# A change to a kernel

A Trainium2 kernel in raw Bass. Each change is traced through the code before it is run; then its result is given, and at the end why.

## The inputs

From the reference program:

~~~python
D_MODEL = 1024
BATCH = 1
SEQ = 512
DEPTH = 1
DEC_BATCH = 8
DEC_SEQ = 4
PAST_LEN = 4096
PAGE_SIZE = 128
RET_HEADS = 4
RET_QK_DIM = D_MODEL // 8
RET_V_DIM = D_MODEL // 4
RET_CHUNK = 128
RET_THETA = 10000.0
RET_QK = RET_HEADS * RET_QK_DIM
RET_V = RET_HEADS * RET_V_DIM
ATT_GROUPS = ((128, 1), (512, 4), (2048, 16))
N_GROUPS = 3
ATT_HEADS = 4
ATT_HEAD_DIM = 64
ROPE_DIM = ATT_HEAD_DIM // 4
ROPE_THETA = 500000.0
BAND_BLOCK = 128
ATT_W = N_GROUPS * ATT_HEADS * ATT_HEAD_DIM
ATT_OUT = ATT_HEADS * ATT_HEAD_DIM
D_FF = 2816
CONV_W = 3
EPS = 1e-6
IN_WIDTHS = (RET_QK, RET_QK, RET_V, RET_V, ATT_W, ATT_W, ATT_W, D_MODEL, D_MODEL)
D_IN = 2 * RET_QK + 2 * RET_V + 3 * ATT_W + 2 * D_MODEL
kernel_name = 'hybrid_retention_dilated_attn_convffn_step'
F32 = jnp.float32
_drawn_inputs = setup_inputs
def setup_inputs(seed: int = 0) -> dict:
    key = jax.random.key(seed)
    ks = jax.random.split(key, 24)
    nrm = jax.random.normal
    L = DEPTH
    def gain(k):
        return 1.0 + 0.02 * nrm(k, (L, D_MODEL), F32)
    def win_len(w):
        return min(w, PAST_LEN)
    return {
        'x_prompt': nrm(ks[0], (BATCH, SEQ, D_MODEL), F32),
        'x_sample': nrm(ks[1], (DEC_BATCH, DEC_SEQ, D_MODEL), F32),
        'cache_kv_g0': nrm(ks[2], (L, DEC_BATCH, win_len(ATT_GROUPS[0][0]), 2, ATT_HEADS, ATT_HEAD_DIM), F32),
        'cache_kv_g1': nrm(ks[3], (L, DEC_BATCH, win_len(ATT_GROUPS[1][0]), 2, ATT_HEADS, ATT_HEAD_DIM), F32),
        'cache_kv_g2': nrm(ks[4], (L, DEC_BATCH, win_len(ATT_GROUPS[2][0]), 2, ATT_HEADS, ATT_HEAD_DIM), F32),
        'state_ret': 0.5 * nrm(ks[5], (L, DEC_BATCH, RET_HEADS, RET_QK_DIM, RET_V_DIM), F32),
        'state_conv': nrm(ks[6], (L, DEC_BATCH, CONV_W - 1, 2 * D_FF), F32),
        'norm_mix_pre': gain(ks[7]),
        'w_in': nrm(ks[8], (L, D_MODEL, D_IN), F32) * D_MODEL ** -0.5,
        'w_branch_ret': nrm(ks[9], (L, RET_V, D_MODEL), F32) * RET_V ** -0.5,
        'w_branch_attn': nrm(ks[10], (L, ATT_OUT, D_MODEL), F32) * ATT_OUT ** -0.5,
        'w_out': nrm(ks[11], (L, D_MODEL, D_MODEL), F32) * D_MODEL ** -0.5,
        'norm_mix_post': gain(ks[12]),
        'norm_ffn_pre': gain(ks[13]),
        'w_ffn_up': nrm(ks[14], (L, D_MODEL, 2 * D_FF), F32) * D_MODEL ** -0.5,
        'conv_w': nrm(ks[15], (L, CONV_W, 2 * D_FF), F32) * CONV_W ** -0.5,
        'conv_b': 0.02 * nrm(ks[16], (L, 2 * D_FF), F32),
        'w_ffn_down': nrm(ks[17], (L, D_FF, D_MODEL), F32) * D_FF ** -0.5,
        'norm_ffn_post': gain(ks[18]),
    }
def setup_inputs(seed=0):
    import zlib
    import numpy as np
    out = dict(_drawn_inputs(seed))
    spreads = {}
    factors = {'norm_mix_post': 3.51, 'norm_ffn_pre': 2.754, 'conv_b': 3.427, 'norm_ffn_post': 5.004}
    for name, (base, spread) in spreads.items():
        noise = np.random.default_rng([zlib.crc32(name.encode()), seed]).standard_normal(out[name].shape)
        drawn = base * np.exp(spread * noise) if base else spread * noise
        out[name] = __import__('jax').numpy.asarray(drawn.astype(out[name].dtype))
    for name, factor in factors.items():
        out[name] = (out[name] * factor).astype(out[name].dtype)
    return out
~~~

## The kernel

This version passes the check below. Parts that the changes do not touch are left out, as marked.

~~~python
import itertools
import math
from contextlib import ExitStack
import numpy as np
import concourse.bass as bass
from concourse import mybir
D = 1024
KT = D // 128
SEQ = 512
NB = 8
DT = 4
TS = NB * DT
NTOK = SEQ + TS
HALF = NTOK // 2
TILES = 5
PAST = 4096
RH, DK, DV, CHUNK = 4, 128, 256, 128
GROUPS = ((128, 1), (512, 4), (2048, 16))
NG, AH, HD = 3, 4, 64
# ... lines 20 to 23 left out
NEG = -1e30
S_RET, S_ATT, S_RG, S_GB, S_GA, S_BA = 0, 16, 34, 42, 58, 66
S_OUT = S_BA + 2
# ... lines 27 to 29 left out
BA_W = 256
BLOCKS = ([(S_RET + 4 * n, 4, 2, 512) for n in range(4)] + [(S_ATT + 4 * n, 4, 2, 512) for n in range(4)]
          + [(S_ATT + 16, 2, 4, 256)]
          + [(S_OUT + 4 * n, 4, 2, 512) for n in range(2)] + [(S_DN + 11 * n, 11, 2, 512) for n in range(2)])
# ... lines 34 to 39 stand in the diff
def rows(i):
    return 128 if i < 4 else TS
# ... lines 42 to 54 left out
def psum_uses():
    order = []
    for i in range(TILES):
        for half in range(2):
# ... lines 59 to 61 left out
    for c in range(4):
        order.append((("S", c), 5))
# ... lines 64 to 72 stand in the diff
        order += [(("pt", n - 1, e), 6 + e) for e in range(2)]
# ... lines 74 to 80 left out
        for half in range(2):
# ... lines 82 to 95 left out
    out, at = {}, 0
# ... lines 97 to 156 left out
GAMMA_CHUNK = [float(x) for x in np.exp(log_decay() * CHUNK)]
GAMMA_STEP = [float(x) for x in np.exp(log_decay() * DT)]
def build_layer(nc, a, o):
    F, R = mybir.dt.float32, mybir.dt.float32r
# ... lines 161 to 163 left out
    def sb(name, at, shape, dt=F):
        return nc.alloc_sbuf_tensor_at(name, shape, dt, offset=base + 4 * at)
    T1h = sb("T1h", 0, [128, KT, NTOK], R)
    T1l = sb("T1l", 4352, [128, KT, NTOK], R)
    T1s = sb("T1s", 8704, [128, KT, TS])
# ... lines 169 to 180 left out
    ss_r, rt_r, rs_r = (col(16 + 20 * k, 20) for k in range(3))
    mx = col(76, 8).rearrange("p (a b) -> p a b", a=2)
    nm, den, rden = col(84, 2), col(86, 2), col(88, 2)
    ss_n, rt_n, rs_n = (col(90 + 15 * k, 15) for k in range(3))
# ... lines 185 to 187 left out
    X = (STAT + 144 + 7) // 8 * 8
    ATT = X + 17168
# ... lines 190 to 193 left out
    QT = X + 2304
# ... lines 195 to 197 left out
    V0 = QT + 6912
    vt = sb("v", V0, [128, 4, D])
    vs = sb("v_s", V0 + 4096, [128, D])
# ... lines 201 to 203 left out
    akT = sb("akT", ATT + 3264, [128, 6, NTOK])
# ... lines 205 to 211 left out
    at = SCR
# ... lines 213 to 221 left out
    S0 = sb("S0", at, [128, 4, 2, DV]); at += 2048
    qm = sb("qm", at, [128, 2, NB, 32]); at += 512
# ... lines 224 to 235 left out
    at = SCR
# ... lines 237 to 240 left out
    at = SCR + 3840
# ... lines 242 to 250 left out
    srow = sb("srow", X + 7808, [128, NG, 160])
    at = SCR
# ... lines 253 to 259 stand in the diff
    assert at <= SCR + 3840
# ... lines 261 to 265 left out
    xo = sb("xo", X, [128, TILES, D])
# ... lines 267 to 289 left out
    fo = sb("fo", 0, [128, TILES, D])
    gfin = sb("gfin", 5120, [128, D])
# ... lines 292 to 303 left out
    P = [ctx.enter_context(nc.psum_tensor(f"bank{n}", [128, 512], F)) for n in range(8)]
    def sem(name):
        return ctx.enter_context(nc.semaphore(name))
    w_raw = [sem(f"w_raw{n}") for n in range(2)]
    w_hi, w_lo, w_used, w_seen = sem("w_hi"), sem("w_lo"), sem("w_used"), sem("w_seen")
# ... lines 309 to 312 left out
    bank_free = {n: sem(f"bank_free{n}") for n in range(4, 8)}
# ... lines 314 to 318 left out
    g2_in, gfin_in, cvs_in = sem("g2_in"), sem("gfin_in"), sem("cvs_in")
# ... lines 320 to 323 left out
    vs_hi, vs_lo = sem("vs_hi"), sem("vs_lo")
# ... lines 325 to 332 stand in the diff
    state_out_done = sem("state_out_done")
# ... lines 334 to 339 left out
    s_step, pads_ready, qbd_ready, v_used, s_probs = (sem("s_step"), sem("pads_ready"), sem("qbd_ready"),
# ... lines 341 to 346 left out
    conv_done, tail_done, head_ready, conv_tap = sem("conv_done"), sem("tail_done"), sem("head_ready"), sem("conv_tap")
# ... lines 348 to 354 stand in the diff
        bank, n = USES[key]
        eng.wait_ge(bank_free[bank], n + 1)
    def filled(eng, key):
        bank, n = USES[key]
        eng.wait_ge(bank_full[bank], n + 1)
        return P[bank]
# ... lines 361 to 376 left out
    def _(sp):
# ... lines 378 to 422 left out
        sp.wait_ge(av_out, 16 * (NG + 1))
        for g in range(NG):
            W = GROUPS[g][0]
            for which in range(2):
                sp.dma_start(o[f"s_kv_g{g}"][0, :, W - DT:W, which].rearrange("b t h d -> b t (h d)"),
# ... lines 428 to 439 stand in the diff
        def step(ins):
            steps[0] += 1
            ins.then_inc(pool_step, 1)
            pool.wait_ge(pool_step, steps[0])
# ... lines 444 to 447 left out
        for j in range(2):
            pool.wait_ge(w_hi, j + 1)
            nc.gpsimd.tensor_tensor(wlo[:, j, :], wraw[:, j, :], whi[:, j, :].bitcast(F), ALU.subtract).then_inc(w_lo, 1)
        state_in = a["state_ret"]
        state_out = o["s_ret"]
        def load_state(h, p):
            if h:
# ... lines 455 to 460 stand in the diff
            pool.dma_start(dst, prompt[:, 4 - min(GROUPS[g][0], SEQ) // 128:4]).then_inc(signal, 16)
        pool.wait_ge(w_used, 2)
# ... lines 463 to 467 left out
        for c in range(4):
            if c:
                filled(pool, ("U", c - 1, 1))
            nc.gpsimd.tensor_tensor(kd[:].rearrange("p (h d) -> p h d", h=RH),
# ... lines 472 to 477 stand in the diff
                                         crv("kdecs")[0:TS, c:c + 1].broadcast_to([TS, 128]), ALU.mult))
# ... lines 479 to 484 left out
            if c >= 1:
# ... lines 486 to 492 left out
                else:
# ... lines 494 to 506 stand in the diff
        for g in range(NG):
# ... lines 508 to 512 left out
        def load_piece(n):
            b, g, t = n // 6, n // 2 % NG, 2 * (n % 2)
            if n >= 3:
                pool.wait_ge(s_step, n - 2)
            if g == 0:
                pool.dma_start(kvk[:, n % 3, 0, :], kv_dram[0][0, b, :, 0].rearrange("n h d -> n (h d)")
                               ).then_inc(kk_in[n % 3], 16)
            else:
                src = kv_dram[g][0, b].rearrange("(n r) c h d -> n r c (h d)", r=GROUPS[g][1])[:, t:t + 2, 0]
                pool.dma_start(kvk[:, n % 3], src).then_inc(kk_in[n % 3], 16)
            src = qs_dram[4 * b + t:4 * b + t + 2, 256 * g:256 * g + 256].unsqueeze(0).broadcast_to([128, 2, 256])
# ... lines 524 to 539 stand in the diff
            b, g = value_piece(n)
# ... lines 541 to 544 left out
            place = kvv[n % 9 // 3][:, n % 3]
# ... lines 546 to 556 left out
        nc.gpsimd.memset(pad1[:], 0.0).then_inc(pads_ready, 1)
# ... lines 558 to 569 stand in the diff
        pool.wait_ge(n_rt, 2 * TILES)
        step(nc.gpsimd.memset(ub[:, :, :, 0:2], 0.0))
# ... lines 572 to 585 left out
        for j in range(2 * FT // 4):
            emptied(pool, ("cv", j))
            pool.dma_start(o["p_conv"][0, 0, :, 512 * j:512 * j + 512], cvrow[0:2, j % 2, :]).then_inc(cv_out[j % 2], 16)
# ... lines 589 to 599 stand in the diff
# ... lines 600 to 602 left out
    def _(act):
        steps = [0]
        def step(ins):
            steps[0] += 1
            ins.then_inc(act_step, 1)
            act.wait_ge(act_step, steps[0])
        def w_split(s):
            act.wait_ge(w_raw[s % 2], 16 * (s // 2 + 1))
            if S_OUT <= s <= S_OUT + 4:
                act.wait_ge(w_used, S_BA)
            elif s in (S_OUT + 5, S_UP):
                act.wait_ge(w_used, S_BA + (1 if s == S_UP else 2))
            elif s in (S_OUT + 6, S_OUT + 7):
                act.wait_ge(mix_sum, KT)
            elif s >= 2:
                act.wait_ge(w_used, s - 1)
            nc.scalar.activation(w_halves(s)[0], wraw[:, s % 2, :], ACT.Copy).then_inc(w_hi, 1)
        def split_evac(key, Th, Ts, k0, i):
            b = filled(act, key)
            n = rows(i)
            src = b[:, 0:4 * n].rearrange("p (k n) -> p k n", k=4)
            c = cols(i) if key[0] != "h2" else HEAD_COLS[i]
            ins = nc.scalar.activation(Th[:, k0:k0 + 4, c], src, ACT.Copy)
            if i == 4 and Ts is not None:
                ins = nc.scalar.activation(Ts[:, k0:k0 + 4, :], src, ACT.Copy)
            ins.then_inc(split_hi, 1)
# ... lines 629 to 676 left out
        def half_squares(first_bi, x, junk_, base):
            for i in range(TILES):
# ... lines 679 to 682 left out
                nc.scalar.activation(junk_[0:r, 0:512], x[0:r, i, 0:512], ACT.Square, accum_out=ss_h[0:r, i:i + 1]
                                     ).then_inc(half_sq, 1)
            act.wait_ge(half_sq, base + TILES)
# ... lines 686 to 692 stand in the diff
                    src = P[i][:, :]
                else:
                    act.wait_ge(b_free[4], bi + 1)
# ... lines 696 to 707 stand in the diff
                nc.scalar.activation(junk[0:r], xin[0:r, i, :], ACT.Square, accum_out=ss_x[0:r, i:i + 1]).then_inc(x_sq, 1)
# ... lines 709 to 719 stand in the diff
            BLK_RV: (lambda i: vt[:, i, 0:512], ((512, 1.0),)),
# ... lines 721 to 732 left out
        def outputs_evac(c):
# ... lines 734 to 738 left out
            for h in range(RH):
                if h % 2 == 0:
                    emptied(act, ("O", c, h // 2))
                if 5 * c + h:
                    act.wait_ge(on_sq, 5 * c + h)
                nc.scalar.activation(rjunk[:], vt[:, c, DV * h:DV * h + DV], ACT.Square,
                                     accum_out=ss_r[:, 4 * c + h:4 * c + h + 1]).then_inc(on_sq, 1)
# ... lines 746 to 758 stand in the diff
                                 accum_out=ss_r[0:TS, 16 + h:17 + h]).then_inc(on_sq, 1)
        for bi in range(BLK_OUT):
            first, n = BLOCKS[bi][:2]
            for s in range(n - 1):
# ... lines 763 to 765 left out
                if s == 1 and bi in (5, 6, 7):
# ... lines 767 to 772 stand in the diff
                filled(act, ("t", prev, 4))
# ... lines 774 to 778 left out
# ... lines 779 to 784 stand in the diff
            evac_block(bi, dst, sample_dst[bi], scales)
# ... lines 786 to 801 stand in the diff
                                     ).then_inc(bank_free[USES[("r", g, i)][0]], 1)
        def gated_hi(k):
            act.wait_ge(r_ready, k + 1)
            nc.scalar.activation(rTh[:, k, :], gt[:, k % 4, :], ACT.Copy).then_inc(r_hi, 1)
# ... lines 806 to 818 stand in the diff
            for half in range(2):
                ins = nc.scalar.activation(gt[:, s % 4, HALF * half:HALF * half + HALF], P[2 * (s % 2) + half][:, 0:HALF],
                                           ACT.Tanh, scale=0.5)
            ins.then_inc(e_ready, 1)
# ... lines 823 to 1022 left out
        first, n = BLOCKS[BLK_DN][:2]
# ... lines 1024 to 1035 left out
    def _(pe):
        mm = nc.tensor.matmul
# ... lines 1038 to 1042 left out
        def turn(key, srcs, n, m=128):
            b, full = open_bank(key)
            for k, src in enumerate(srcs):
                last = nc.tensor.transpose(b[0:m, k * n:(k + 1) * n], src, ident[0:n, 0:n])
            last.then_inc(full, 1)
        def b_block(bi, Th, Tl, Ts, between=None, ready=None, operand=None, tail=1, ahead=0):
            first, n, per, w = BLOCKS[bi]
            quarter = w // 4
            def part(i, k, slot, kk):
                st, sp_ = k == 0, k == n * per - 1
                if k == 0:
                    if ready:
                        ready(i)
                    if bi:
                        pe.wait_ge(b_free[i], bi)
                Wh, Wl = whi[:, slot % 2, kk * w:(kk + 1) * w], wlo[:, slot % 2, kk * w:(kk + 1) * w]
                xh, xl = Th(k, cols(i)), Tl(k, cols(i))
                one = mm(P[i][:, 0:w], xh, Wh, start=st, stop=False)
                mm(P[i][:, 0:w], xh, Wl, start=False, stop=False)
                return one, mm(P[i][:, 0:w], xl, Wh, start=False, stop=sp_)
# ... lines 1063 to 1080 left out
            K = []
            for s in range(n):
                slot = first + s
                late = s == 0 and ready
                pair = range(s, min(s + 2, n)) if s % 2 == 0 else ()
                if not late:
                    for both in pair:
# ... lines 1088 to 1102 stand in the diff
                            last.then_inc(b_full, 1)
# ... lines 1104 to 1119 left out
        def a_tile(slot, Th, Tl, kt, banks, mid=None, w0=0):
            for half in range(2):
                if half and mid:
                    mid()
                dst = P[banks + half][:, 0:HALF]
                c = slice(HALF * half, HALF * half + HALF)
                for k in range(kt):
                    cut = slice(w0 + 128 * k, w0 + 128 * k + 128)
                    Wh, Wl = whi[:, slot % 2, cut], wlo[:, slot % 2, cut]
                    mm(dst, Wh, Th[:, k, c], start=k == 0, stop=False)
                    mm(dst, Wh, Tl[:, k, c], start=False, stop=False)
                    last = mm(dst, Wl, Th[:, k, c], start=False, stop=k == kt - 1)
            return last
# ... lines 1133 to 1181 left out
            last.then_inc(full, 1)
# ... lines 1183 to 1188 stand in the diff
                outputs(c)
# ... lines 1190 to 1194 left out
        def sample_head(h):
            emptied(pe, ("Ss",))
# ... lines 1197 to 1211 stand in the diff
                last.then_inc(full, 1)
# ... lines 1213 to 1219 left out
        for bi in range(BLK_OUT):
            def between(s, bi=bi):
                if bi in (1, 2) and s == 1:
# ... lines 1223 to 1236 stand in the diff
                pe.wait_ge(b_free[2 * s], BLK_AV2 + 1)
# ... lines 1238 to 1247 stand in the diff
            banks = [open_bank(("s", n, e)) for e in range(2)]
# ... lines 1249 to 1313 left out
        def sample_scores():
            pe.wait_ge(s_step, 48)
            turn(("st",), [sTk[:, g, :] for g in range(NG)], 128)
            pe.wait_ge(qbd_ready, 1)
# ... lines 1318 to 1324 stand in the diff
            turn(("sp",), [srow[:, g, 0:128] for g in range(NG)], 128)
# ... lines 1326 to 1372 left out
        def branch(n):
            slot, w0 = S_BA + n // 4, BA_W * (n % 4)
            pe.wait_ge(w_lo, slot + 1)
            for half in range(2):
                b, full = open_bank(("ba", n, half))
                dst = b[:, 0:HALF]
                c = slice(HALF * half, HALF * half + HALF)
                for k in range(2):
                    cut = slice(w0 + 128 * k, w0 + 128 * k + 128)
                    Wh, Wl = whi[:, slot % 2, cut], wlo[:, slot % 2, cut]
                    mm(dst, Wh, aoh[:, k, c], start=k == 0, stop=False)
                    mm(dst, Wh, aol[:, k, c], start=False, stop=False)
                    last = mm(dst, Wl, aoh[:, k, c], start=False, stop=k == 1)
                last.then_inc(full, 1)
        def branch_slot_done(n):
            emptied(pe, ("ba", n, 1))
            pe.sem_inc(w_used, 1)
# ... lines 1390 to 1400 left out
        def out_tile(bi, i, s, seen=0, full=False):
# ... lines 1402 to 1420 left out
        def out_step(s):
# ... lines 1422 to 1427 left out
            for i in range(4):
# ... lines 1429 to 1431 left out
                if s == 3:
                    if i < 3:
                        last.then_inc(b_full, 1)
# ... lines 1435 to 1454 stand in the diff
            turn_wide("h2", hn, NORM_ORDER[p], p % 2)
# ... lines 1456 to 1534 left out
    def _(dve):
        v = nc.vector
        steps = [0]
        def step(ins):
            steps[0] += 1
            ins.then_inc(dve_step, 1)
            dve.wait_ge(dve_step, steps[0])
        def w_split(s):
            dve.wait_ge(w_hi, s + 1)
            hi, lo = w_halves(s)
            v.tensor_tensor(lo, wraw[:, s % 2, :], hi.bitcast(F), ALU.subtract).then_inc(w_lo, 1)
        def split_evac(key, Th, Tl, k0, i):
            b = filled(dve, key)
            n = rows(i)
            dve.wait_ge(split_hi, SPLIT_NO[key] + 1)
            src = b[:, 0:4 * n].rearrange("p (k n) -> p k n", k=4)
            c = cols(i) if key[0] != "h2" else HEAD_COLS[i]
            hi = Th[:, k0:k0 + 4, c].bitcast(F)
            v.tensor_tensor(Tl[:, k0:k0 + 4, c], src, hi, ALU.subtract).then_inc(bank_free[USES[key][0]], 1)
# ... lines 1554 to 1557 left out
        def rope(bi):
            buf = RBk if bi == BLK_RK else RBq
            for i in range(TILES):
# ... lines 1561 to 1577 left out
                else:
# ... lines 1579 to 1584 left out
                    for side in range(2):
                        last = v.tensor_tensor(tn[:, :, 8 * side:8 * side + 8], x[:, :, 8 - 8 * side:16 - 8 * side],
                                               sin[:, 8 * side:8 * side + 8].unsqueeze(1).broadcast_to([r, 8, 8]), ALU.mult)
# ... lines 1588 to 1603 stand in the diff
        dve.wait_ge(cleared, 4)
# ... lines 1605 to 1618 left out
        def state_update(c, j):
            key = ("U", c, j)
            b = filled(dve, key)
            for e in range(2):
# ... lines 1623 to 1626 left out
                else:
                    ins = v.scalar_tensor_tensor(state[:, h, :], state[:, h, :], GAMMA_CHUNK[h], src, ALU.mult, ALU.add)
            ins.then_inc(bank_free[USES[key][0]], 1)
        def sample_queries(h):
            if h >= 2:
                filled(dve, ("Os", h - 2))
            dst = bass.AP(qm, (h % 2) * 256, [[512, 128], [36, NB], [1, DT]])
            v.tensor_tensor(dst, qT[:, h, SEQ:NTOK].rearrange("p (b t) -> p b t", t=DT),
                            crv("qdecs", RH)[:, h, :].rearrange("p (b t) -> p b t", t=DT), ALU.mult).then_inc(qm_ready, 1)
# ... lines 1636 to 1669 stand in the diff
            b, g, t = n // 6, n // 2 % NG, 2 * (n % 2)
# ... lines 1671 to 1778 left out
        def mix_low(n):
            p = n % 3
            dve.wait_ge(mix_hi, n + 1)
            v.scalar_tensor_tensor(mTl[:, n, :], mtmp[:, p, :], 0.5, mTh[:, n, :].bitcast(F), ALU.mult, ALU.subtract
                                   ).then_inc(mix_lo, 1)
        def branch_gated(n):
            if n >= 3:
                dve.wait_ge(mix_lo, n - 2)
            for half in range(2):
# ... lines 1788 to 1790 left out
                v.scalar_tensor_tensor(mtmp[:, n % 3, c], sga[:, n, c], 1.0, b[:, 0:HALF], ALU.add, ALU.mult
                                       ).then_inc(bank_free[USES[key][0]], 1)
            emptied(dve, ("ba", n, 0))
# ... lines 1794 to 1803 stand in the diff
            dve.wait_ge(half_sq, count)
            v.tensor_scalar(ss_h[:, 0:4], ss_h[:, 0:4], 1.0 / D, EPS, ALU.mult, ALU.add)
            v.tensor_scalar(ss_h[0:TS, 4:5], ss_h[0:TS, 4:5], 1.0 / D, EPS, ALU.mult, ALU.add).then_inc(half_bias, 1)
        def scaled(out, x, i, at_, gain, signal):
            r = rows(i)
            rs = rs_n[0:r, at_ + i:at_ + i + 1]
            step(v.reciprocal(rs, rt_n[0:r, at_ + i:at_ + i + 1]))
            src = P[i][:, :] if i < 4 else x[0:r, 4, 512:1024]
            ins = v.scalar_tensor_tensor(out[0:r, 512:1024], src, rs, gain[0:r, 512:1024], ALU.mult, ALU.mult)
            if i < 4:
                ins.then_inc(b_free[i], 1)
            v.scalar_tensor_tensor(out[0:r, 0:512], x[0:r, i, 0:512], rs, gain[0:r, 0:512], ALU.mult, ALU.mult
                                   ).then_inc(signal, 1)
# ... lines 1817 to 1896 left out
        first, n = BLOCKS[BLK_DN][:2]
        for s in range(2 * n):
            if s == 2 * n - 1:
                half_means(2 * TILES)
            if first + s + 2 < NSLOT:
# ... lines 1902 to 1915 stand in the diff
_OUTS = (("y_prompt", (1, SEQ, D)), ("y_sample", (NB, DT, D)),
# ... lines 1917 to 1930 left out
    parts = [b_slots(ret[:, 512 * n:512 * n + 512], 2) for n in range(4)]
# ... lines 1932 to 1962 left out
~~~

## The check

Each version is built for the chip and then run in the instruction-level simulator with its race detector on. The run must end, and the outputs must be finite and agree with the reference within bounds. A version can fail by a data race, a semaphore race, a deadlock, NaN or inf, wrong values, a read of memory that it has not written, or a refusal by the build. The simulator fills memory that was never written with NaN and refuses most reads of bytes that still belong to an earlier tile. The race detector takes semaphore waits and drains, with what follows from them, as order. Queue order serves between TensorE's matmuls and transposes, except in the row-tile case below; on another engine it does not order a compute instruction's write after an earlier compute instruction's read, whatever the distance. It also counts as data races, when nothing orders them, two engines on one PSUM bank and 32-partition quadrant, reads included; two matmuls from different row tiles of one tiling mode into one bank and quadrant; and two Pool instructions in which different Q7 cores both read or both write the same 16 partitions, the cores being counted from each operand's start partition. A wait on an engine's compute instruction covers its earlier compute instructions. Most reads of SBUF or PSUM bytes last written under another tensor's name are refused, padding included.

## Change 1, to the kernel above

~~~diff
--- before.py
+++ after.py
@@ -34,6 +34,7 @@
 BLK_RQ, BLK_RK, BLK_RV, BLK_AQ, BLK_AQK, BLK_AK, BLK_AV, BLK_AV2, BLK_OUT, BLK_DN = 0, 1, 2, 4, 5, 6, 7, 8, 9, 11
 ROPE_BLOCKS = (BLK_RQ, BLK_RK, BLK_AQ, BLK_AQK, BLK_AK)
 NORM_ORDER = (4, 0, 1, 2, 3)
+LAST_ORDER = (4, 0, 1, 2, 3)
 ROOTS = {key: n + 1 for n, key in enumerate((("m", 0), ("m", 1), ("h", 0), ("h", 1), ("m", 2), ("h", 2), ("m", 3), ("h", 3), ("m", 4), ("h", 4)))}
 HEAD_COLS = {0: slice(0, 128), 1: slice(128, 256), 4: slice(256, 288), 2: slice(288, 416), 3: slice(416, 544)}
 UP_HALVES = ((0, 288), (288, 256))
@@ -64,9 +65,11 @@
         if c == 0:
             order.append((("Ss",), 6))
         else:
+            order += [(("Us", c - 1, p), (7, 6)[p % 2]) for p in (2, 3)]
             order += turned(BLK_AQ + c - 1)
         order += [(("O", c, 0), 6), (("O", c, 1), 7), (("U", c, 0), 5), (("U", c, 1), 5)]
-        order += [(("Os", c), 6)] + [(("Us", c, p), (7, 5)[p % 2]) for p in range(4)]
+        order += [(("Os", c), 6)] + [(("Us", c, p), (7, 5)[p]) for p in range(2)]
+    order += [(("Us", RH - 1, p), (7, 6)[p % 2]) for p in (2, 3)]
     order += [(("r", g, i), 4 + (i + 1) % 4) for g in range(2) for i in range(TILES)]
     order += [(("s", 0, e), 4 + e) for e in range(2)]
     for n in range(1, 9):
@@ -253,7 +256,8 @@
     pad0 = sb("pad0", at, [128, 256]); at += 256
     pad1 = sb("pad1", at, [128, 2, 1024]); at += 2048
     pnew = sb("pnew", at, [128, NG, 128]); at += 384
-    qbd = sb("qbd", at, [128, NG, 2, 128]); at += 768
+    qbd = [sb(f"qbd{g}", place, [128, 2, 128]) for g, place in enumerate((8704, 8960, V0 + 7424))]
+    assert V0 + 5120 + 4 * NTOK <= V0 + 7424
     osel = sb("osel", at, [128, 4, HD]); at += 256
     orow = sb("orow", at, [128, HD]); at += 64
     aosf = sb("aosf", at, [128, 2, 32]); at += 64
@@ -325,8 +329,8 @@
     kd_ready, qd_ready, qm_ready, km_ready = sem("kd_ready"), sem("qd_ready"), sem("qm_ready"), sem("km_ready")
     s0_in = [sem(f"s0_in{n}") for n in range(4)]
     s1_out = [sem(f"s1_out{n}") for n in range(4)]
-    on_sq, rt_ready = sem("on_sq"), sem("rt_ready")
-    rs_ready, o_ready = sem("rs_ready"), sem("o_ready")
+    on_sq, rt_ready, os_first = sem("on_sq"), sem("rt_ready"), sem("os_first")
+    o_ready = sem("o_ready")
     e_ready, r_ready, r_hi, r_lo = sem("e_ready"), sem("r_ready"), sem("r_hi"), sem("r_lo")
     k_out, av_out = sem("k_out"), sem("av_out")
     qs_out = sem("qs_out")
@@ -348,7 +352,6 @@
     gelu_done, f_done, f_hi, f_lo = sem("gelu_done"), sem("f_done"), sem("f_hi"), sem("f_lo")
     half_sq, half_bias, x_scaled = sem("half_sq"), sem("half_bias"), sem("x_scaled")
     y_sq, y_rt, y_ready = sem("y_sq"), sem("y_rt"), sem("y_ready")
-    y_scaled, y_half = sem("y_scaled"), sem("y_half")
     y_out = sem("y_out")
     cv_out = [sem(f"cv_out{n}") for n in range(2)]
     def emptied(eng, key):
@@ -428,12 +431,13 @@
                              new_kv_dram[:, which, 256 * g:256 * g + 256].rearrange("(b t) n -> b t n", b=NB)
                              ).then_inc(windows_moved, 16)
         sp.wait_ge(windows_moved, 16 * (NB * (8 + 2 + 1) + 2 * NG))
-        for i in range(TILES):
-            sp.wait_ge(y_ready, i + 1)
-            sp.wait_ge(y_half, i + 1)
+        for p, i in enumerate(LAST_ORDER):
             dst = o["y_prompt"][0, 128 * i:128 * i + 128, :] if i < 4 else o["y_sample"].rearrange("b t d -> (b t) d")
-            sp.dma_start(dst, fo[0:rows(i), i, :]).then_inc(y_out, 16)
-        sp.wait_ge(y_out, 16 * TILES)
+            parts = ((0, 512), (512, 1024)) if p == TILES - 1 else ((0, 1024),)
+            for c0, c1 in parts:
+                sp.wait_ge(y_ready, 2 * p + c1 // 512)
+                sp.dma_start(dst[:, c0:c1], fo[0:rows(i), i, c0:c1]).then_inc(y_out, 16)
+        sp.wait_ge(y_out, 16 * (TILES + 1))
     @block.gpsimd
     def _(pool):
         steps = [0]
@@ -455,6 +459,9 @@
                 pool.wait_ge(s1_out[p], 16 * h)
             pool.dma_start(S0[:, p], state_in[0, 2 * p:2 * p + 2, h].rearrange("b k v -> k b v")
                            ).then_inc(s0_in[p], 16)
+        def store_state(h, p):
+            emptied(pool, ("Us", h, p))
+            pool.dma_start(state_out[0, 2 * p:2 * p + 2, h].rearrange("b k v -> k b v"), S0[:, p]).then_inc(s1_out[p], 16)
         def store_prompt(which, g, prompt, signal):
             order = "(p n) h d -> p n (h d)" if which and g else "(n p) h d -> p n (h d)"
             dst = o[f"p_kv_g{g}"][0, 0, :, which].rearrange(order, p=128)
@@ -472,6 +479,11 @@
                                     RBk[:, c, :].rearrange("p (h d) -> p h d", h=RH),
                                     crv("kdec").unsqueeze(2).broadcast_to([128, RH, 128]), ALU.mult
                                     ).then_inc(kd_ready, 1)
+            if c:
+                for q in (2, 3):
+                    store_state(c - 1, q)
+                for q in (2, 3):
+                    load_state(c, q)
             if c:
                 filled(pool, ("Us", c - 1, 3))
             step(nc.gpsimd.tensor_tensor(ks[0:TS], RBk[0:TS, 4, 128 * c:128 * c + 128],
@@ -494,13 +506,13 @@
                     for g in (1, 2):
                         store_prompt(0, g, RBq[:, 0:4, 256 * (g - 1):256 * g], k_out)
                     pool.dma_start(new_kv_dram[:, 0, 256:768], RBq[0:TS, 4, :]).then_inc(k_out, 16)
-            for q in range(4):
-                emptied(pool, ("Us", c, q))
-                pool.dma_start(state_out[0, 2 * q:2 * q + 2, c].rearrange("b k v -> k b v"), S0[:, q]
-                               ).then_inc(s1_out[q], 16)
+            for q in (0, 1):
+                store_state(c, q)
             if c < 3:
-                for q in range(4):
+                for q in (0, 1):
                     load_state(c + 1, q)
+        for q in (2, 3):
+            store_state(RH - 1, q)
         pool.dma_start(o["p_ret"][0, 0].rearrange("h k v -> k h v"), state[:]).then_inc(state_out_done, 16)
         for i in range(TILES):
             pool.wait_ge(b_free[i], BLK_AV2 + 1)
@@ -524,16 +536,19 @@
             pool.dma_start(qbc[n % 3][:], src).then_inc(q_in[n % 3], 16)
         pool.wait_ge(qs_out, 32)
         pool.wait_ge(k_out, 16 * (NG + 2))
-        for n in range(48):
+        for n in range(3):
             load_piece(n)
-        pool.wait_ge(s_step, 48)
-        step(nc.gpsimd.memset(qbd[:], 0.0))
+        for g in range(NG):
+            last = nc.gpsimd.memset(qbd[g][:], 0.0)
+        step(last)
         for g in range(NG):
             for hp in range(2):
                 for par in range(2):
-                    dst = qbd[64 * par:64 * par + 64, g, hp, :].rearrange("p (n h) -> p n h", h=4)[:, :, 2 * hp + par]
+                    dst = qbd[g][64 * par:64 * par + 64, hp, :].rearrange("p (n h) -> p n h", h=4)[:, :, 2 * hp + par]
                     last = nc.gpsimd.tensor_copy(dst, aqT[64 * par:64 * par + 64, 2 * g + hp, SEQ:NTOK])
         last.then_inc(qbd_ready, 1)
+        for n in range(3, 48):
+            load_piece(n)
         pool.wait_ge(av_out, 16 * (NG + 1))
         pool.wait_ge(w_used, S_GA)
         def load_values(n):
@@ -558,12 +573,18 @@
         for n in range(6, 24):
             load_values(n)
         pool.wait_ge(mix_lo, KT)
-        for i in range(TILES):
+        def load_residual(i):
             r = rows(i)
             pool.dma_start(xr[0:r, i, :], a["x_prompt"][0, 128 * i:128 * i + 128, :] if i < 4 else
                            a["x_sample"].rearrange("b t d -> (b t) d")).then_inc(x_again[i], 16)
+        pool.wait_ge(w_raw[1], 16 * ((S_OUT + 5) // 2 + 1))
+        load_residual(4)
         pool.dma_start(gpost[:], a["norm_mix_post"].broadcast_to([128, D])).then_inc(g2_in, 16)
+        pool.wait_ge(w_raw[0], 16 * ((S_OUT + 6) // 2 + 1))
+        load_residual(0)
         pool.dma_start(gffn[:], a["norm_ffn_pre"].broadcast_to([128, D])).then_inc(g2_in, 16)
+        for i in (1, 2, 3):
+            load_residual(i)
         pool.wait_ge(w_used, S_UP)
         pool.dma_start(cvs[:], a["conv_state"]).then_inc(cvs_in, 16)
         filled(pool, ("h2", NORM_ORDER[-1], 1))
@@ -589,11 +610,6 @@
             pool.dma_start(o["s_conv"][0].rearrange("b t n -> (b t) n")[:, 512 * j:512 * j + 512], cvrow[2:18, j % 2, :]
                            ).then_inc(cv_out[j % 2], 16)
         pool.dma_start(gfin[:], a["norm_ffn_post"].broadcast_to([128, D])).then_inc(gfin_in, 16)
-        for i in range(TILES):
-            pool.wait_ge(y_scaled, i + 1)
-            r = rows(i)
-            nc.gpsimd.tensor_tensor(fo[0:r, i, 0:512], fo[0:r, i, 0:512], xo[0:r, i, 0:512], ALU.add
-                                    ).then_inc(y_half, 1)
         pool.wait_ge(state_out_done, 16)
         pool.wait_ge(k_out, 16 * (NG + 2))
         pool.wait_ge(av_out, 16 * (NG + 1))
@@ -686,7 +702,7 @@
             step(nc.scalar.activation(junk_[:, 0:1], eps[:, 0:1], ACT.Sqrt))
         def roots(bi, x, junk_, at_, squared, rooted):
             act.wait_ge(half_bias, 2)
-            for i in range(TILES):
+            for p, i in enumerate(LAST_ORDER):
                 r = rows(i)
                 if i < 4:
                     tile_end(bi, i)
@@ -696,12 +712,12 @@
                     src = x[0:r, 4, 512:1024]
                 nc.scalar.activation(junk_[0:r, 0:512], src, ACT.Square, accum_out=ss_n[0:r, at_ + i:at_ + i + 1]
                                      ).then_inc(squared, 1)
-                act.wait_ge(squared, i + 1)
+                act.wait_ge(squared, p + 1)
                 nc.scalar.activation(rt_n[0:r, at_ + i:at_ + i + 1], ss_n[0:r, at_ + i:at_ + i + 1], ACT.Sqrt, scale=1.0 / D,
                                      bias=ss_h[0:r, i:i + 1]).then_inc(rooted, 1)
         act.wait_ge(cleared, 2)
         step(nc.scalar.activation(rt_x[:, 0:1], eps[:, 0:1], ACT.Sqrt))
-        for i in range(TILES + 2):
+        for i in range(TILES + 1):
             if i < TILES:
                 r = rows(i)
                 act.wait_ge(x_in[i], 16)
@@ -709,11 +725,13 @@
                 act.wait_ge(x_sq, i + 1)
                 nc.scalar.activation(rt_x[0:r, i:i + 1], ss_x[0:r, i:i + 1], ACT.Sqrt, scale=1.0 / D,
                                      bias=eps[0:r, 0:1]).then_inc(x_rt, 1)
-            if i >= 2:
+            if i == 1:
+                w_split(0)
+            if i:
                 for half in range(2):
-                    split_evac(("x", i - 2, half), T1h, T1s, 4 * half, i - 2)
-            if i in (1, 2):
-                w_split(i - 1)
+                    split_evac(("x", i - 1, half), T1h, T1s, 4 * half, i - 1)
+            if i == 2:
+                w_split(1)
         dests = {
             BLK_RQ: (lambda i: RBq[:, i, :], ((512, 1.0),)),
             BLK_RK: (lambda i: RBk[:, i, :], ((512, DK ** -0.5),)),
@@ -746,13 +764,16 @@
         def values_hi(h):
             if h == 0:
                 act.wait_ge(b_free[4], BLK_RV + 2)
+            else:
+                filled(act, ("Us", h - 1, 3))
             for block_ in (0, 2):
                 ins = nc.scalar.activation(vs3[TS * block_:TS * block_ + TS], vs[0:TS, DV * h:DV * h + DV], ACT.Copy)
             ins.then_inc(vs_hi, 1)
         def sample_outputs_evac(h):
-            filled(act, ("Us", h, 3))
+            act.wait_ge(vs_lo, h + 1)
             b = filled(act, ("Os", h))
-            nc.scalar.activation(vs[0:TS, DV * h:DV * h + DV], b[0:TS, 0:DV], ACT.Copy).then_inc(bank_free[6], 1)
+            nc.scalar.activation(vs[0:TS, DV * h:DV * h + DV], b[0:TS, 0:DV], ACT.Copy).then_inc(os_first, 1)
+        def sample_square(h):
             emptied(act, ("Os", h))
             act.wait_ge(on_sq, 5 * h + 4)
             nc.scalar.activation(rjunk[0:TS], vs[0:TS, DV * h:DV * h + DV], ACT.Square,
@@ -767,6 +788,8 @@
                     turn_evac(bi - 1)
                 if s == 2 and 4 <= bi < 8:
                     values_hi(bi - 4)
+                    if bi > 4:
+                        sample_square(bi - 5)
                     outputs_evac(bi - 4)
             if bi in (BLK_AQ, BLK_AQK, BLK_AK):
                 prev = {BLK_AQ: BLK_RQ, BLK_AQK: BLK_AQ, BLK_AK: BLK_AQK}[bi]
@@ -779,6 +802,7 @@
             if bi == BLK_RV:
                 act.wait_ge(cleared, 3)
             if bi == BLK_AV2:
+                sample_square(3)
                 act.wait_ge(on_sq, 20)
                 nc.scalar.activation(rt_r[:], ss_r[:], ACT.Sqrt, scale=1.0 / DV, bias=eps[:, 0:1]).then_inc(rt_ready, 1)
             dst, scales = dests[bi]
@@ -786,16 +810,8 @@
             w_split(first + n + 1)
             if 4 <= bi < 8:
                 sample_outputs_evac(bi - 4)
-        def scaled_outputs(g):
-            act.wait_ge(rs_ready, 1)
-            for i in range(TILES):
-                src = vt[:, i, :] if i < 4 else vs[0:TS, :]
-                for h in (2 * g, 2 * g + 1):
-                    c = slice(DV * h, DV * h + DV)
-                    ins = nc.scalar.activation(src[:, c], src[:, c], ACT.Copy, scale=rs_r[0:rows(i), 4 * i + h:4 * i + h + 1])
-                ins.then_inc(o_ready, 1)
-        def turned_outputs(g):
-            for i in range(TILES):
+        def turned_outputs(g, tiles):
+            for i in tiles:
                 b = filled(act, ("r", g, i))
                 n = rows(i)
                 nc.scalar.activation(oT[g][:, :, cols(i)], b[:, 0:4 * n].rearrange("p (k n) -> p k n", k=4), ACT.Copy
@@ -806,13 +822,12 @@
         for q in range(4):
             act.wait_ge(s1_out[q], 16 * RH)
         act.wait_ge(k_out, 16 * (NG + 2))
-        scaled_outputs(0)
         for s in range(8):
             if s in (1, 3):
-                turned_outputs(s // 2)
+                turned_outputs(s // 2, range(4))
             w_split(S_RG + s + 2)
-            if s == 2:
-                scaled_outputs(1)
+            if s in (1, 3):
+                turned_outputs(s // 2, (4,))
             act.wait_ge(w_used, S_RG + s + 1)
             if s >= 4:
                 act.wait_ge(r_lo, s - 3)
@@ -1088,15 +1103,22 @@
                         made = sample_part(both)
                     if s % 2 == 0 and s + 2 >= n:
                         made[-1].then_inc(b_full, 1)
-                pe.wait_ge(w_lo, slot + 1)
+                last_two = tail == 2 and s == n - 1
+                if not last_two:
+                    pe.wait_ge(w_lo, slot + 1)
                 K += [(s * per + kk, slot, kk) for kk in range(per)]
                 if tail == 2 and s == n - 2:
                     continue
                 tiles = range(4)
                 ones = []
+                if last_two:
+                    for i in range(2):
+                        for k in K[:per]:
+                            ones.append(part(i, *k)[0])
+                    pe.wait_ge(w_lo, slot + 1)
                 if s == n - 1 or late:
                     for i in tiles:
-                        for k in K:
+                        for k in K[per:] if last_two and i < 2 else K:
                             one, last = part(i, *k)
                             ones.append(one)
                         if s == n - 1 and i != 3:
@@ -1183,6 +1205,8 @@
         def retention_part(c, s):
             if s == 0:
                 scores(c)
+                if c:
+                    sample_states(c - 1, (2, 3))
             elif s == 1:
                 if c:
                     turn_block(BLK_AQ + c - 1)
@@ -1197,15 +1221,18 @@
             ob, ofull = open_bank(("Os", h))
             mm(ob[0:TS, 0:DV], PTs[0:TS, h, :], vs[0:TS, DV * h:DV * h + DV], start=True, stop=False)
             pe.wait_ge(qm_ready, h + 1)
+            for e in range(2):
+                for p in range(4):
+                    if e == 0:
+                        pe.wait_ge(s0_in[p], 16 * (h + 1))
+                    last = mm(ob[32 * p:32 * p + TS, 0:DV], qm[:, h % 2, 2 * p + e, :], S0[:, p, e, :],
+                              start=e == 0 and p > 0, stop=e == 1)
+            last.then_inc(ofull, 1)
             pe.wait_ge(km_ready, h + 1)
             pe.wait_ge(vs_lo, h + 1)
-            for p in range(4):
-                pe.wait_ge(s0_in[p], 16 * (h + 1))
-                for e in range(2):
-                    last = mm(ob[0:TS, 0:DV], qm[:, h % 2, 2 * p + e, :], S0[:, p, e, :], start=False,
-                              stop=p == 3 and e == 1)
-                if p == 3:
-                    last.then_inc(ofull, 1)
+            sample_states(h, (0, 1))
+        def sample_states(h, pairs):
+            for p in pairs:
                 b, full = open_bank(("Us", h, p))
                 for e in range(2):
                     last = mm(b[:, DV * e:DV * e + DV], km[0:3 * TS, 2 * p + e, :], vs3[0:3 * TS, :], start=True, stop=True)
@@ -1223,14 +1250,15 @@
                     turn_block(bi - 1)
                 if 4 <= bi < 8:
                     retention_part(bi - 4, s)
+                elif bi == BLK_AV2 and s == 0:
+                    sample_states(RH - 1, (2, 3))
             b_block(bi, *(T1_by_class if bi == BLK_AV else T1), between=between, ready=x_ready if bi == 0 else None,
                     ahead=S_OUT - S_RG if bi == BLK_AV2 else 0)
-        def turn_outputs(g):
-            for i in range(TILES):
-                pe.wait_ge(o_ready, 5 * g + i + 1)
-                r = rows(i)
-                src = vt[:, i, :] if i < 4 else vs[0:TS, :]
-                turn(("r", g, i), [src[:, 128 * (4 * g + k):128 * (4 * g + k) + 128] for k in range(4)], r)
+        def turn_outputs(g, i):
+            pe.wait_ge(o_ready, 5 * g + i + 1)
+            r = rows(i)
+            src = vt[:, i, :] if i < 4 else vs[0:TS, :]
+            turn(("r", g, i), [src[:, 128 * (4 * g + k):128 * (4 * g + k) + 128] for k in range(4)], r)
         for s in range(8):
             pe.wait_ge(w_lo, S_RG + s + 1)
             if s < 2:
@@ -1238,10 +1266,12 @@
                 pe.wait_ge(b_free[2 * s + 1], BLK_AV2 + 1)
             else:
                 pe.wait_ge(a_free[s % 2], s // 2)
-            a_tile(S_RG + s, T1h, T1l, KT, 2 * (s % 2)).then_inc(w_used, 1)
+            a_tile(S_RG + s, T1h, T1l, KT, 2 * (s % 2), (lambda s=s: turn_outputs(s // 2, 4)) if s in (1, 3) else None
+                   ).then_inc(w_used, 1)
             if s in (0, 2):
                 pe.wait_ge(b_free[4], BLK_AV2 + 1)
-                turn_outputs(s // 2)
+                for i in range(4):
+                    turn_outputs(s // 2, i)
         def att_scores(n):
             qb, hp = n // 2, n % 2
             tile, deep = slice(128 * qb, 128 * qb + 128), 32 * (qb + 1)
@@ -1318,7 +1348,7 @@
             b, full = open_bank(("sn",))
             for g in range(NG):
                 for hp in range(2):
-                    last = mm(b[:, 32 * g:32 * g + 32], qbd[:, g, hp, :], akT[:, 2 * g + hp, SEQ:NTOK], start=hp == 0, stop=hp == 1)
+                    last = mm(b[:, 32 * g:32 * g + 32], qbd[g][:, hp, :], akT[:, 2 * g + hp, SEQ:NTOK], start=hp == 0, stop=hp == 1)
             last.then_inc(full, 1)
         def sample_turn():
             pe.wait_ge(s_probs, 1)
@@ -1435,20 +1465,21 @@
                     else:
                         last.then_inc(w_used, 4)
         pe.wait_ge(os_lo, 1)
-        for n in range(6):
+        for n in range(4):
             branch(n)
-            if n == 4:
-                branch_slot_done(3)
         pe.wait_ge(a_free[0], 16)
         pe.wait_ge(a_free[1], 16)
         for i in range(5):
             pe.wait_ge(b_free[i], BLK_OUT)
         out_step(0)
+        branch(4)
+        branch_slot_done(3)
+        branch(5)
+        out_step(1)
         branch(6)
         branch(7)
-        out_step(1)
+        out_step(2)
         branch_slot_done(7)
-        out_step(2)
         out_step(3)
         def turn_hidden(p):
             pe.wait_ge(h_ready, p + 1)
@@ -1588,16 +1619,16 @@
                     step(last)
                     v.tensor_tensor(x, tc, tn, ALU.add).then_inc(rope_done, 1)
         dve.wait_ge(gpre_in, 16)
-        for i in range(TILES + 2):
+        for i in range(TILES + 1):
             if i < TILES:
                 r = rows(i)
                 dve.wait_ge(x_rt, i + 1)
                 if i >= 2:
                     filled(dve, ("x", i - 2, 1))
                 norm_scale(xn[0:r, i % 2, :], xin[0:r, i, :], rt_x[0:r, i:i + 1], rs_x[0:r, i:i + 1], gpre[0:r]).then_inc(x_norm, 1)
-            if i >= 2:
+            if i:
                 for half in range(2):
-                    split_evac(("x", i - 2, half), T1h, T1l, 4 * half, i - 2)
+                    split_evac(("x", i - 1, half), T1h, T1l, 4 * half, i - 1)
         dve.wait_ge(w_lo, 2)
         dve.wait_ge(ca_in, 16)
         dve.wait_ge(cr_in, 16)
@@ -1636,34 +1667,57 @@
         def values_lo(h):
             dve.wait_ge(vs_hi, h + 1)
             v.tensor_tensor(vs3[TS:2 * TS], vs[0:TS, DV * h:DV * h + DV], vs3[0:TS].bitcast(F), ALU.subtract).then_inc(vs_lo, 1)
-        def new_sample_states(h):
-            for p in range(4):
+        def scaled_outputs(g):
+            for i in range(TILES):
+                src = vt[:, i, :] if i < 4 else vs[0:TS, :]
+                for h in (2 * g, 2 * g + 1):
+                    c = slice(DV * h, DV * h + DV)
+                    ins = v.tensor_scalar(src[:, c], src[:, c], rs_r[0:rows(i), 4 * i + h:4 * i + h + 1], None, ALU.mult)
+                ins.then_inc(o_ready, 1)
+        def new_sample_states(h, pairs):
+            for p in pairs:
                 key = ("Us", h, p)
                 b = filled(dve, key)
                 v.scalar_tensor_tensor(S0[:, p], S0[:, p], GAMMA_STEP[h], b[:, :].rearrange("p (e n) -> p e n", e=2),
                                        ALU.mult, ALU.add).then_inc(bank_free[USES[key][0]], 1)
+        def sample_outputs(h):
             if h + 2 < RH:
                 sample_queries(h + 2)
+            dve.wait_ge(os_first, h + 1)
+            b = filled(dve, ("Os", h))
+            out = vs[0:TS, DV * h:DV * h + DV]
+            for p in range(1, 4):
+                ins = v.tensor_tensor(out, b[32 * p:32 * p + TS, 0:DV], out, ALU.add)
+                if p < 3:
+                    step(ins)
+            ins.then_inc(bank_free[6], 1)
         for bi in range(BLK_OUT):
             first, n = BLOCKS[bi][:2]
             for s in range(n - 1):
                 w_split(first + s + 2)
+                if bi == BLK_AV2:
+                    new_sample_states(RH - 1, (2, 3))
                 if 4 <= bi < 8:
                     if s == 0:
                         decayed(bi - 4)
+                        if bi > 4:
+                            new_sample_states(bi - 5, (2, 3))
                     else:
                         state_update(bi - 4, s - 1)
                     if s == 2:
                         values_lo(bi - 4)
-            w_split(first + n + 1)
-            if 4 <= bi < 8:
-                new_sample_states(bi - 4)
-            if bi in ROPE_BLOCKS:
-                rope(bi)
             if bi == BLK_AV2:
                 dve.wait_ge(rt_ready, 1)
                 step(v.reciprocal(rs_r[:], rt_r[:]))
-                v.tensor_scalar(rs_r[:], rs_r[:], 0.5, None, ALU.mult).then_inc(rs_ready, 1)
+                step(v.tensor_scalar(rs_r[:], rs_r[:], 0.5, None, ALU.mult))
+            w_split(first + n + 1)
+            if 4 <= bi < 8:
+                new_sample_states(bi - 4, (0, 1))
+                sample_outputs(bi - 4)
+            if bi in ROPE_BLOCKS:
+                rope(bi)
+            for g in range(2) if bi == BLK_AV2 else ():
+                scaled_outputs(g)
         pieces = itertools.count()
         def sample_piece():
             n = next(pieces)
@@ -1794,10 +1848,12 @@
             emptied(dve, ("ba", n, 1))
             v.tensor_tensor(mtmp[:, n % 3, :], mtmp[:, n % 3, :], mixr[:, n, :], ALU.add).then_inc(mix_sum, 1)
         for n in range(KT):
+            if n in (4, 6):
+                mix_low(n - 1)
             branch_gated(n)
             if n in (1, 3, 5, 7):
                 w_split(S_OUT + n // 2)
-            if n:
+            if n and n not in (4, 6):
                 mix_low(n - 1)
         mix_low(KT - 1)
         def half_means(count):
@@ -1902,14 +1958,22 @@
                 w_split(first + s + 2)
             if s < 11:
                 conv_rows(s)
-        dve.wait_ge(gfin_in, 16)
-        for i in range(TILES):
+            if 0 <= s - (2 * n - 1 - TILES) < TILES:
+                i = s - (2 * n - 1 - TILES)
+                dve.wait_ge(half_sq, 2 * TILES)
+                dve.wait_ge(gfin_in, 16)
+                step(v.tensor_tensor(fo[0:rows(i), i, 0:512], fo[0:rows(i), i, 0:512], gfin[0:rows(i), 0:512], ALU.mult))
+        for p, i in enumerate(LAST_ORDER):
             r = rows(i)
-            dve.wait_ge(y_rt, i + 1)
-            scaled(fo[:, i, :], fo, i, 10, gfin, y_scaled)
-            dve.wait_ge(y_scaled, i + 1)
-            v.tensor_tensor(fo[0:r, i, 512:1024], fo[0:r, i, 512:1024], xo[0:r, i, 512:1024], ALU.add
-                            ).then_inc(y_ready, 1)
+            rs = rs_n[0:r, 10 + i:11 + i]
+            dve.wait_ge(y_sq, p + 1)
+            src = P[i][:, :] if i < 4 else fo[0:r, 4, 512:1024]
+            step(v.tensor_tensor(fo[0:r, i, 512:1024], src, gfin[0:r, 512:1024], ALU.mult))
+            dve.wait_ge(y_rt, p + 1)
+            step(v.reciprocal(rs, rt_n[0:r, 10 + i:11 + i]))
+            for half in range(2):
+                c = slice(512 * half, 512 * half + 512)
+                v.scalar_tensor_tensor(fo[0:r, i, c], fo[0:r, i, c], rs, xo[0:r, i, c], ALU.mult, ALU.add).then_inc(y_ready, 1)
     ctx.close()
 _INS = ("x_prompt", "x_sample", "cache_kv_g0", "cache_kv_g1", "cache_kv_g2", "state_ret", "norm_mix_pre",
         "norm_mix_post", "norm_ffn_pre", "norm_ffn_post")
~~~

### Trace

1. Hunks in order.
 - `LAST_ORDER` is added.
 - `psum_uses`: `("Us", h, 2/3)` move after the next head's scores, on banks 7 and 6.
 - `qbd` becomes three tensors at 8704, 8960 and V0+7424.
 - `rs_ready`, `y_scaled` and `y_half` go; `os_first` comes.
 - SP stores y in a new order.
 - Pool: `store_state`, early qbd, residual order, and the final adds removed.
 - ACT: `roots` order, start-up lag 1, `sample_square`, `turned_outputs(g, tiles)`.
 - PE: `last_two`, column-tiled `("Os", h)`, split `sample_states`, `turn_outputs` mid-tile, out/branch order.
 - DVE: takes `scaled_outputs`, `sample_outputs` and a new ending.

2. Banks for the split states. After head c-1 the list holds Os on 6, Us0 on 7, Us1 on 5; then S(c) on 5, then Us2 on 7, Us3 on 6. PE at s=0 runs `scores(c)` and `sample_states(c - 1, (2, 3))`. S(c) needs Us1 emptied, which DVE does at the end of block bi-1. Us3 needs Os emptied, which `sample_outputs` does there through `bank_free[6]`. DVE empties Us2 and Us3 at s=0 after `decayed`. For the last head, PE runs them at `BLK_AV2`, s=0. The DVE line `if bi == BLK_AV2: new_sample_states(RH - 1, (2, 3))` has no test on s; with n=2, `range(n - 1)` makes one trip, so it runs once.

3. Can km, vs3 or S0 be overwritten early? Pool rebuilds ks only after `filled(pool, ("Us", c - 1, 3))`, and ACT's `values_hi` for h>0 has the same wait. `load_state(c, q)` waits `s1_out[p]` at 16*c, after the matching `store_state`. PE waits `s0_in[p]` for all four p before the Os products. Each pair is stored RH times, so ACT's wait on `16 * RH` is met.

4. Os in four quadrants. The PTs product starts quadrant 0. For e=0 the p=0 product has start False and adds to it, while p=1..3 start their own quadrants. The Trainium skill states that the clear covers the bank times the written quadrants, so no group clears another. Outputs start at partition 0, 32, 64 and 96 with M=32, which are legal column tiles.

5. Os evacuation. ACT waits `vs_lo` h+1, so DVE's `values_lo` read of this vs slice is over; it copies quadrant 0 and increments `os_first`. DVE then adds `b[32 * p:32 * p + TS]` to `out`, each add stepped. Each add has one PSUM and one SBUF input, within the skill's limit of one PSUM tensor input. ACT's `sample_square` waits for the bank to be emptied. Counts: outputs_evac(h) brings `on_sq` to 5h+4, the square makes 5h+5, and the next outputs_evac waits 5(h+1). At `BLK_AV2` the total is 20, matching `act.wait_ge(on_sq, 20)`.

6. `scaled_outputs` on DVE. `rt_ready` follows all squares; reciprocal and multiply by 0.5 are stepped before rs_r serves as a pointer scalar. `o_ready` rises to 10 in the order 5g+i+1 that PE waits on. Moving that wait ahead of `w_split(first + n + 1)` needs only ACT work that precedes ACT's own split there.

7. Does turning tile 4 mid-tile deadlock? Banks for i=0..4 are 5, 6, 7, 4, 5. At s=1 PE needs r(g,0) emptied; ACT runs `turned_outputs(0, range(4))` before its `w_split(S_RG + 3)`, which waits for PE's second tile. ACT empties tile 4 next. PE's slot S_RG+1 low half came from DVE in block AV2, so no cycle is visible; s=3 is alike.

8. Early qbd. Pool has waited `b_free[i] >= BLK_AV2 + 1` for all five tiles, so the sample matmuls on T1s are done when 8704 is cleared; the gates read only T1h and T1l. T1s is 8*32=256 words, so it ends at 8960. The owner of 8960..9216 is in a left-out line. qbd2 ends at V0+7680, which is X+16896, below ATT at X+17168. Every byte is memset under the new name, then `step(last)` covers the three memsets before the copies. `aqT` was evacuated in blocks before AV2's evacuation, so the same wait appears to cover it. PE still waits `qbd_ready`.

9. Start-up lag. DVE trip i does norm(i), then evacuates x(i-1). ACT does `w_split(0)` at i=1 before x(0), and `w_split(1)` after x(1). PE's first block is `late`, so its four tiles wait only for slot 0 before the pair is needed. The order holds.

10. `last_two`: K carries slot n-2's entries, whose `w_lo` was waited; tiles 0 and 1 take K[:per] early and K[per:] after the last wait. Start and stop depend on k, so sums are unchanged.

11. Out and branch order. `out_step(1)` follows branch 5 and needs mixes 0..3; DVE now runs `mix_low(3)` before `branch_gated(4)`. `out_step(2)` needs `mix_low(5)`, run before `branch_gated(6)`. Slots 68, 69 and 70 are split at n=1, 3, 5. Those precede the need.

12. Residual waits. Slot 73 is odd, 37th fill, 16*37; slot 74 is the 38th even fill. The next fill of one raw buffer follows its split, so no two loads share the count. gpost and tile 4 are issued before the wait for slot 74. No loop through Pool appears.

13. Ending. DVE multiplies fo's first half by gfin at s=16..20 after `half_sq` 10 and `gfin_in`. If ACT took its second half-squares only after its last splits, s=16 would block; that placement is left out. All conv rows end at s=10, ahead of the gfin load. In the final loop `y_sq` p+1 ends ACT's read of P[i], so the two engines do not share a bank. `y_ready` rises by 2 per tile; SP waits 2p+2, or 2p+1 then 2p+2 on the last. Stores number 4+2=6, equal to TILES+1.

14. Forecast: no fault follows from the printed lines. The riskiest new access is the early clear of qbd over T1s, closed by Pool's wait on `b_free[i]` at `BLK_AV2 + 1`. The residue is the owner of 8960 and ACT's half-square placement. A pass is expected.

Verdict before the run: it passes the check (chance of passing: 77 in 100).

### Result

The version passed the check. It also gave the right result on a Trainium2 chip.

## Why change 1 passed

A near version failed with a data race:

~~~text
RaceCondition: Single-core race (core 0)
WRITE(v_s_63) without proper synchronization with prior op READ(v_s_63) which is DVE instruction #88, but this WRITE is only synchronized with DVE instructions through #84.
Prior Instruction I-8239 : DVE TensorTensor wait:S[vs_hi]>=1 out=[dt.float32r@vs3_75_set+8192:[[256, 32], [1, 256]]] in=[dt.float32@v_s_63_set:[[1024, 32], [1, 256]], dt.float32@vs3_75_set:[[256, 32], [1, 256]]] op=AluOpType.subtract  update:S[vs_lo]++1
Current Instruction I-1387 : ACT Activation wait:S[bank_full6]>=10 out=[dt.float32@v_s_63_set:[[1024, 32], [1, 256]]] in=[dt.float32@bank6_set:[[512, 32], [1, 256]], 0, 1, 0] func=ActivationFunctionType.Copy  update:S[os_first]++1
~~~

From that version to this one:

~~~diff
--- before.py
+++ after.py
@@ -771,4 +771,5 @@
             ins.then_inc(vs_hi, 1)
         def sample_outputs_evac(h):
+            act.wait_ge(vs_lo, h + 1)
             b = filled(act, ("Os", h))
             nc.scalar.activation(vs[0:TS, DV * h:DV * h + DV], b[0:TS, 0:DV], ACT.Copy).then_inc(os_first, 1)
~~~

The place where the near version breaks is the overwrite of `vs` in `sample_outputs_evac`. DVE's `values_lo(h)` reads `vs[0:TS, DV * h:DV * h + DV]`, and ACT then writes the same slice. Formerly ACT waited `filled(act, ("Us", h, 3))`, and PE filled that bank only after `pe.wait_ge(vs_lo, h + 1)`, so DVE's read was covered indirectly. Change 1 moves that state product to the next block and drops ACT's wait. PE now runs the Os products and `last.then_inc(ofull, 1)` before `pe.wait_ge(vs_lo, h + 1)`, so a full Os bank says nothing about `values_lo`. The added `act.wait_ge(vs_lo, h + 1)` restores the order directly.

The near version differs only by lacking that line. Its message names the pair: DVE's I-8239, which reads `v_s_63` and increments `vs_lo`, and ACT's I-1387, waiting only on `bank_full6`>=10 and incrementing `os_first`. ACT's synchronisation reaches only DVE #84, while the read is #88. The deciding rule, from the stated check and the message, is that only waits and drains, with what follows from them, order a write after another engine's read; the architecture skill page agrees that engines synchronise only through semaphores.

The trace in hindsight. The forecast was right. Step 5 decided it: it names `vs_lo` h+1 as what ends DVE's `values_lo` read before ACT copies quadrant 0, the very pair in the near version's message. It does not say that the former wait on `("Us", h, 3)` had covered this. One detail of step 5 is false: not each add is stepped, since `if p < 3: step(ins)` steps only the first two, and the third increments `bank_free[6]`, on which `sample_square` waits. Step 3 is loose: PE does not wait for all four `s0_in[p]` ahead of the Os products, but for each p just before that p's first product. Neither changes the verdict. Recounted: `on_sq` reaches 20, `o_ready` 10, y stores 6, fo scaling runs at s=16..20, and qbd2 ends at X+16896. Steps 8 and 13 rested on left-out lines, the owner of 8960..9216 and the place of ACT's half-squares; step 6 leaned on ACT's order. The pass settles these for the checker, and the chip run gave the right result. Step 14 ranked the qbd clear as riskiest, whereas the near failure lay in step 5's access.

To carry over. When a change moves a product whose full signal another engine waited on, list every wait the producer made before that signal, and check that each buffer the waiter overwrites still has a wait covering its other readers.
